# A change to a kernel

A Trainium2 kernel in Tile. Each change is traced through the code before it is run; then its result is given, and at the end why.

## The inputs

From the reference program:

~~~python
D_MODEL = 1024
BATCH = 1
SEQ = 256
DEPTH = 2
N_HEADS = 16
HEAD_DIM = D_MODEL // N_HEADS
D_FF = 4 * D_MODEL
N_MIXERS = 2
N_A_LAYERS = (DEPTH + 1) // 2
N_B_LAYERS = DEPTH // 2
NUM_BUCKETS = 32
MAX_DISTANCE = 128
MOBA_BLOCK = 256
MOBA_TOPK = 3
MOBA_Q_CHUNK = 64
DSA_Q_LORA = 256
DSA_KV_LORA = 256
IDX_HEADS = 8
IDX_DIM = 64
DSA_TOPK_MAX = 256
DSA_Q_CHUNK = 128
DSA_IN_DIM = DSA_Q_LORA + DSA_KV_LORA + IDX_DIM + IDX_HEADS
EPS = 1e-6
NEG = -1e30
kernel_name = "hybrid_moba_dsa_decoder"
_drawn_inputs = setup_inputs
def setup_inputs(seed: int = 0) -> dict:
    key = jax.random.key(seed)
    ks = jax.random.split(key, 20)
    D, H, Dh = D_MODEL, N_HEADS, HEAD_DIM
    nrm = lambda k, shape, s: jax.random.normal(k, shape, jnp.float32) * s
    gain = lambda k, shape: 1.0 + 0.05 * jax.random.normal(k, shape, jnp.float32)
    return {
        "x": nrm(ks[0], (BATCH, SEQ, D), 1.0),
        "rel_bias": nrm(ks[1], (NUM_BUCKETS, H), 0.2),
        "ln_attn": gain(ks[2], (DEPTH, D)),
        "ln_mlp": gain(ks[3], (DEPTH, D)),
        "moba_w_qkv": nrm(ks[4], (N_A_LAYERS, D, 3 * D), D ** -0.5),
        "moba_w_o": nrm(ks[5], (N_A_LAYERS, D, D), D ** -0.5),
        "dsa_w_in": nrm(ks[6], (N_B_LAYERS, D, DSA_IN_DIM), D ** -0.5),
        "dsa_g_q": gain(ks[7], (N_B_LAYERS, DSA_Q_LORA)),
        "dsa_g_kv": gain(ks[8], (N_B_LAYERS, DSA_KV_LORA)),
        "dsa_w_uq": nrm(ks[9], (N_B_LAYERS, DSA_Q_LORA, H * Dh), DSA_Q_LORA ** -0.5),
        "dsa_w_qi": nrm(ks[10], (N_B_LAYERS, DSA_Q_LORA, IDX_HEADS * IDX_DIM), DSA_Q_LORA ** -0.5),
        "dsa_w_uk": nrm(ks[11], (N_B_LAYERS, H, Dh, DSA_KV_LORA), DSA_KV_LORA ** -0.5),
        "dsa_w_uv": nrm(ks[12], (N_B_LAYERS, H, DSA_KV_LORA, Dh), DSA_KV_LORA ** -0.5),
        "dsa_w_o": nrm(ks[13], (N_B_LAYERS, H * Dh, D), (H * Dh) ** -0.5),
        "mlp_w_up": nrm(ks[14], (DEPTH, D, D_FF), D ** -0.5),
        "mlp_w_down": nrm(ks[15], (DEPTH, D_FF, D), 0.5 * D_FF ** -0.5),
        "final_norm": gain(ks[16], (D,)),
    }
def setup_inputs(seed=0):
    import zlib
    import numpy as np
    out = dict(_drawn_inputs(seed))
    spreads = {}
    factors = {'dsa_g_kv': 3.604}
    for name, (base, spread) in spreads.items():
        noise = np.random.default_rng([zlib.crc32(name.encode()), seed]).standard_normal(out[name].shape)
        drawn = base * np.exp(spread * noise) if base else spread * noise
        out[name] = __import__('jax').numpy.asarray(drawn.astype(out[name].dtype))
    for name, factor in factors.items():
        out[name] = (out[name] * factor).astype(out[name].dtype)
    return out
~~~

## The kernel

This version passes the check below.

~~~python
import math
from contextlib import ExitStack
import numpy as np
import concourse.bass as bass
import concourse.tile as tile
from concourse import mybir
from concourse._compat import with_exitstack
import concourse._compat as _compat
def _warn_once_fixed(msg, *args, **kwargs):
    kwargs.pop("level", None)
_compat.warn_once_per_call_stack = _warn_once_fixed
_compat.log.warn_once_per_call_stack = _warn_once_fixed
try:
    import concourse.bass as _b
    _b.log.warn_once_per_call_stack = _warn_once_fixed
except Exception:
    pass
F32 = mybir.dt.float32
F32R = mybir.dt.float32r
AF = mybir.ActivationFunctionType
OP = mybir.AluOpType
PSUM = bass.MemoryType.PSUM
DRAM = bass.MemoryType.DRAM
D = 1024
S = 256
H = 16
DH = 64
FF = 4096
NB = 32
MAXD = 128
CQ = 256
CKV = 256
IH = 8
ID = 64
CIN = CQ + CKV + ID + IH
TOPK = 64
EPS = 1e-6
NEG = -1e30
TAKEN = -3e38
BW = 384
KT = D // 128
NRAW = 2
NHL = 4
@with_exitstack
def decoder_kernel(ctx: ExitStack, tc: tile.TileContext, x, rel_bias, ln_attn, ln_mlp, moba_w_qkv, moba_w_o,
                   dsa_w_in, dsa_g_q, dsa_g_kv, dsa_w_uq, dsa_w_qi, dsa_w_uk, dsa_w_uv, dsa_w_o,
                   mlp_w_up, mlp_w_down, final_norm, onehot, future, ident_in, out):
    nc = tc.nc
    sb = ctx.enter_context(tc.tile_pool(name="sb", bufs=1))
    pp = ctx.enter_context(tc.tile_pool(name="pp", bufs=1, space=PSUM))
    dd = ctx.enter_context(tc.tile_pool(name="dd", bufs=1, space=DRAM))
    def view(t, off, ap):
        return bass.AP(tensor=t.tensor, offset=t.offset + off, ap=ap)
    ctx.enter_context(tc.manual_schedule())
    ALL = slice(None)
    QUARTERS = ((0, 0), (1, 0), (0, 1), (1, 1))
    def tok(t):
        return slice(t * 128, (t + 1) * 128)
    def half(hf):
        return slice(hf * 512, (hf + 1) * 512)
    def shaped(t, shape):
        if len(shape) == 2:
            return t
        names = " ".join(f"d{i}" for i in range(len(shape) - 1))
        return t.rearrange(f"p ({names}) -> p {names}", **{f"d{i}": n for i, n in enumerate(shape[1:])})
    def split(hi, lo, src, eng=None):
        nc.scalar.activation(hi, src, AF.Copy)
        (eng or nc.vector).tensor_tensor(lo, src, hi.bitcast(F32), op=OP.subtract)
    class Chunk:
        def __init__(self, shape, src, parts=4, whole=False, eng=None):
            self.shape, self.src, self.parts, self.whole, self.eng = shape, src, parts, whole, eng
            self.done = False
        def load(self, pieces=None):
            n = math.prod(self.shape[1:])
            self.raw = shaped(sb.tile([128, n], F32, name="raw", tag="raw", bufs=NRAW, padded_shape=[128, 2048]),
                              self.shape)
            n = self.shape[1] // len(self.src)
            for i, s in enumerate(self.src):
                nc.sync.dma_start(self.raw[:, i * n:(i + 1) * n], s)
        def pieces(self):
            if self.whole:
                return [lambda: None]
            n = math.prod(self.shape[1:])
            self.hl = tuple(shaped(sb.tile([128, n], F32R, name=nm, tag=nm, bufs=NHL, padded_shape=[128, 2048]),
                                   self.shape) for nm in ("wh", "wl"))
            n, m = self.shape[1], self.shape[2]
            if n % self.parts == 0:
                n //= self.parts
                cuts = [(ALL, slice(i * n, (i + 1) * n)) for i in range(self.parts)]
            else:
                k = self.parts // n
                cuts = [(ALL, i, slice(j * (m // k), (j + 1) * (m // k))) for i in range(n) for j in range(k)]
            return [lambda c=c: split(self.hl[0][c], self.hl[1][c], self.raw[c], self.eng) for c in cuts]
    chunks = []
    loaded, opened = [0], [0]
    pending = []
    def load_to(n):
        while loaded[0] < min(n, len(chunks)):
            chunks[loaded[0]].load()
            loaded[0] += 1
    def feed(n):
        for _ in range(n):
            if pending:
                pending.pop(0)[1]()
    def open_to(n):
        while opened[0] < min(n, len(chunks)):
            i = opened[0]
            if i >= NHL and not chunks[i - NHL].done:
                return
            ps = chunks[i].pieces()
            for k, p in enumerate(ps):
                last = k == len(ps) - 1 and not chunks[i].whole
                pending.append((i, lambda p=p, last=last, i=i: (p(), load_to(i + 1 + NRAW) if last else None)))
            opened[0] += 1
    def use(i, lazy=False):
        open_to(i + NHL)
        while pending and (not lazy or pending[0][0] <= i):
            feed(1)
        assert opened[0] > i
        return chunks[i].hl
    def finish(*ids):
        for i in ids:
            chunks[i].done = True
    def add(*a, **k):
        chunks.append(Chunk(*a, **k))
        return len(chunks) - 1
    def rows(w, r0, n=2, width=D, pitch=D, c0=0):
        return view(w, r0 * pitch + c0, [[pitch, 128], [128 * pitch, n], [1, width]])
    cV = [add([128, 2, D], [rows(moba_w_qkv, c * 256 + 128 * i, 1, D, 3 * D, 2 * D) for i in range(2)])
          for c in range(4)]
    cQK = [add([128, 2 * KT, 128], [rows(moba_w_qkv, 0, KT, 128, 3 * D, n * D + j * 128) for n in range(2)])
           for j in range(8)]
    cO0 = [add([128, 2, D], [rows(moba_w_o, c * 256)]) for c in range(4)]
    NU = FF // 256
    UK_STEP = 8
    def add_mlp(l):
        up, dn, uk = [], [], None
        for c in range(NU):
            up.append(add([128, KT, 256], [rows(mlp_w_up, l * D, KT, 256, FF, c * 256)]))
            if c > 1:
                dn.append(add([128, 2, D], [rows(mlp_w_down, l * FF + (c - 2) * 256)]))
            if l == 0 and c == UK_STEP:
                uk = add([128, 8, 256], [rows(dsa_w_uk, 0, 8, 256, 256)], whole=True)
        for c in (NU - 2, NU - 1):
            dn.append(add([128, 2, D], [rows(mlp_w_down, l * FF + c * 256)]))
        return up, dn, uk
    cUp0, cDn0, cUk = add_mlp(0)
    cInQ = add([128, KT, CQ], [rows(dsa_w_in, 0, KT, CQ, CIN, 0)])
    cIdx = add([128, KT, ID + IH], [rows(dsa_w_in, 0, KT, ID + IH, CIN, CQ + CKV)], parts=2)
    cQi = add([128, 2, IH * ID], [rows(dsa_w_qi, 0, 2, 512, 512)], parts=2)
    cInKV = add([128, KT, CKV], [rows(dsa_w_in, 0, KT, CKV, CIN, CQ)])
    cUv = add([128, 2, D], [view(dsa_w_uv, ck * 128 * DH, [[DH, 128], [CKV * DH, H], [1, DH]]) for ck in range(2)])
    cUq = add([128, 2, D], [rows(dsa_w_uq, 0)], eng=nc.gpsimd)
    cO1 = [add([128, 2, D], [rows(dsa_w_o, c * 256)]) for c in range(4)]
    cUp1, cDn1, _ = add_mlp(1)
    cFn = add([128, 1, D], [view(final_norm, 0, [[0, 128], [D, 1], [1, D]])], whole=True)
    X = [sb.tile([128, D], F32, name=f"x{t}") for t in range(2)]
    for hf in range(2):
        nc.sync.dma_start(X[0][:, half(hf)], view(x, hf * 512, [[D, 128], [1, 512]]))
    ident = sb.tile([128, 128], F32, name="ident")
    nc.scalar.dma_start(ident, ident_in)
    grow = sb.tile([16, 128], F32, name="grow")
    nc.scalar.dma_start(grow, view(ln_attn, 0, [[128, 16], [1, 128]]))
    load_to(1)
    nc.sync.dma_start(X[1], view(x, 128 * D, [[D, 128], [1, D]]))
    load_to(NRAW)
    grow2 = sb.tile([20, 128], F32, name="grow2")
    nc.scalar.dma_start(grow2[0:16], view(ln_mlp, 0, [[128, 16], [1, 128]]))
    nc.scalar.dma_start(grow2[16:18], view(dsa_g_q, 0, [[128, 2], [1, 128]]))
    nc.scalar.dma_start(grow2[18:20], view(dsa_g_kv, 0, [[128, 2], [1, 128]]))
    table = sb.tile([NB, H], F32, name="table")
    nc.scalar.dma_start(table, rel_bias)
    hot = sb.tile([NB, BW], F32, name="hot", tag="pa", bufs=2)
    nc.scalar.dma_start(hot, onehot)
    fut = sb.tile([H, BW], F32, name="fut", tag="pb", bufs=2)
    nc.scalar.dma_start(fut, future)
    half_neg = sb.tile([128, 1], F32, name="half_neg")
    nc.vector.memset(half_neg, -0.5)
    def mm3(out_ap, a, b, first, last):
        (ah, al), (bh, bl) = a, b
        nc.tensor.matmul(out_ap, ah, bh, start=first, stop=False)
        nc.tensor.matmul(out_ap, ah, bl, start=False, stop=False)
        nc.tensor.matmul(out_ap, al, bh, start=False, stop=last)
    def pair(t, *idx):
        return tuple(p[idx] for p in t)
    turn = [0]
    def psum(name, tag=None):
        if tag is None:
            tag = f"p{turn[0] % 4}"
            turn[0] += 1
        return pp.tile([128, 512], F32, name=name, tag=tag, bufs=4 if tag == "acc" else 1)
    gT = sb.tile([128, 36], F32, name="gT")
    xT = (sb.tile([128, KT, S], F32R, name="xTh"), sb.tile([128, KT, S], F32R, name="xTl"))
    va = (sb.tile([128, 2, D], F32R, name="vah"), sb.tile([128, 2, D], F32R, name="val"))
    vb = tuple(p.rearrange("p k s -> p (k s)").rearrange("p (a b) -> p a b", a=2) for p in xT)
    RS = [sb.tile([128, 2, S], F32, name=f"RS{i}") for i in range(2)]
    bias = sb.tile([128, H, 256], F32, name="bias")
    def sq_mean(src, n, col):
        junk = sb.tile([128, 512], F32, name="junk")
        nc.scalar.activation(junk[:, :src.shape[-1]], src, AF.Square, scale=n ** -0.5, accum_out=col)
    def rstd_of(cols, name):
        acc = cols[0]
        for i, c in enumerate(cols):
            nxt = sb.tile([128, 1], F32, name="ms", tag="ms", bufs=4)
            if i == 0:
                nc.vector.tensor_scalar(nxt, c, EPS, None, op0=OP.add)
            else:
                nc.vector.tensor_tensor(nxt, acc, c, op=OP.add)
            acc = nxt
        r = sb.tile([128, 1], F32, name=name, tag="rstd", bufs=8)
        nc.gpsimd.tensor_tensor(r, acc, half_neg, op=OP.pow)
        return r
    def gained(dst, src_ps, g):
        nc.scalar.activation(dst[0], src_ps, AF.Copy, scale=g)
        nc.vector.scalar_tensor_tensor(dst[1], src_ps, g, dst[0].bitcast(F32), op0=OP.mult, op1=OP.subtract)
    def turn_x(t, hf, gcol):
        ps = psum("xt_ps")
        for i in range(4):
            nc.tensor.transpose(ps[:, tok(i)], X[t][:, tok(4 * hf + i)], ident)
        for i in range(4):
            k = 4 * hf + i
            gained(pair(xT, ALL, k, tok(t)), ps[:, tok(i)], gT[:, gcol + k:gcol + k + 1])
    class Sums:
        def __init__(self):
            self.t = [sb.tile([128, 4], F32, name="ss", tag="ss", bufs=4) for _ in range(2)]
            self.n = [0, 0]
        def add(self, t, src):
            sq_mean(src, D, self.t[t][:, self.n[t]:self.n[t] + 1])
            self.n[t] += 1
        def rstd(self, t):
            return rstd_of([self.t[t][:, i:i + 1] for i in range(self.n[t])], "rx")
    def row_spread(dst, rs, scale=1.0):
        ps = psum("rs_ps")
        for t in range(2):
            nc.tensor.transpose(ps[:, tok(t)], rs[t][:, 0:1].to_broadcast([128, 128]), ident)
        nc.vector.tensor_scalar(dst, ps[:, :S], scale, None, op0=OP.mult)
    def v_store(v, t, hf, ps, r):
        nc.scalar.activation(v[0][:, t, half(hf)], ps, AF.Copy, scale=r)
        nc.vector.scalar_tensor_tensor(v[1][:, t, half(hf)], ps, r, v[0][:, t, half(hf)].bitcast(F32),
                                       op0=OP.mult, op1=OP.subtract)
    def qk_scale(ps, rs2):
        f = sb.tile([128, 2, S], F32, name="qk", tag="fA", bufs=2)
        nc.vector.tensor_tensor(f, ps.rearrange("p (a s) -> p a s", a=2), rs2, op=OP.mult)
        return f
    def qk_split(f, eng=None):
        t = (sb.tile([128, 2, S], F32R, name="qkh", tag="fB", bufs=3),
             sb.tile([128, 2, S], F32R, name="qkl", tag="fC", bufs=3))
        split(*t, f, eng)
        return t
    CS = (slice(0, 128), slice(128, 384))
    class Head:
        def __init__(self, h, mask=None):
            self.h, self.mask = h, mask
            self.rows = slice(h % 2 * 64, h % 2 * 64 + 64)
            self.b = (bias[:, h, 128:256], bias[:, h, 0:256])
        def masked(self):
            bm = sb.tile([128, BW], F32, name="bm", tag="bm", bufs=2)
            for t, c in enumerate(CS):
                nc.gpsimd.tensor_tensor(bm[:, c], self.b[t], self.mask[:, c], op=OP.add)
            self.b = (bm[:, CS[0]], bm[:, CS[1]])
        def logits(self, qk):
            r = self.rows
            lg = psum("lg", "p0")
            mm3(lg[:, 0:128], pair(qk, r, 0, tok(0)), pair(qk, r, 1, tok(0)), True, True)
            mm3(lg[:, 128:384], pair(qk, r, 0, tok(1)), pair(qk, r, 1), True, True)
            sneg = sb.tile([128, BW], F32, name="sneg", tag="pa", bufs=2)
            nmax = sb.tile([128, 2], F32, name="nmax", tag="nmax", bufs=4)
            self.sums = sb.tile([128, 2], F32, name="sums", tag="sums", bufs=4)
            self.p = sb.tile([128, BW], F32, name="p", tag="pb", bufs=2)
            for t, c in enumerate(CS):
                nc.vector.tensor_tensor_reduce(out=sneg[:, c], in0=lg[:, c], in1=self.b[t], scale=-1.0, scalar=3e38,
                                               op0=OP.add, op1=OP.min, accum_out=nmax[:, t:t + 1])
                nc.scalar.activation(self.p[:, c], sneg[:, c], AF.Exp, bias=nmax[:, t:t + 1], scale=-1.0,
                                     accum_out=self.sums[:, t:t + 1])
        def norm(self):
            rinv = sb.tile([128, 2], F32, name="rinv", tag="rinv", bufs=4)
            nc.vector.reciprocal(rinv, self.sums)
            self.pn = sb.tile([128, BW], F32, name="pn", tag="pc", bufs=2)
            for t, c in enumerate(CS):
                nc.gpsimd.tensor_scalar(self.pn[:, c], self.p[:, c], rinv[:, t:t + 1], None, op0=OP.mult)
        def turn(self):
            pt = psum("pt", "p1")
            for i in range(3):
                nc.tensor.transpose(pt[:, tok(i)], self.pn[:, tok(i)], ident)
            self.pT = (sb.tile([128, BW], F32R, name="pth", tag="pd", bufs=2),
                       sb.tile([128, BW], F32R, name="ptl", tag="pe", bufs=2))
            split(*self.pT, pt[:, :BW])
        def values(self, v, oT):
            h, r = self.h, self.rows
            po = psum("po", "p2")
            c = slice(h * 64, (h + 1) * 64)
            mm3(po[:64, 0:256], pair(v, ALL, 0, c), pair(self.pT, ALL, slice(0, 256)), True, False)
            mm3(po[:64, 128:256], pair(v, ALL, 1, c), pair(self.pT, ALL, slice(256, 384)), False, True)
            oh, ol = oT[h // 4]
            split(oh[r, h // 2 % 2], ol[r, h // 2 % 2], po[:64, 0:256])
    def new_oT():
        return [(sb.tile([128, 2, S], F32R, name="oh", tag="bh", bufs=4),
                 sb.tile([128, 2, S], F32R, name="ol", tag="bl", bufs=4)) for _ in range(4)]
    def row_unit(acc, lhs, w, i, t, c, first, last):
        hf = c.start // 512
        mm3(acc[t][hf][:, c.start - hf * 512:c.stop - hf * 512], pair(lhs, ALL, i, tok(t)), pair(w, ALL, i, c),
            first, last)
    def new_acc(name):
        return [[psum(name, "acc") for _ in range(2)] for _ in range(2)]
    def add_x(acc, t, c, sums):
        hf = c.start // 512
        nc.vector.tensor_tensor(X[t][:, c], acc[t][hf][:, c.start - hf * 512:c.stop - hf * 512], X[t][:, c], op=OP.add)
    def close_out(acc, todo, sums, gcol):
        for n, (t, hf) in enumerate(QUARTERS):
            for m, (lhs, w) in enumerate(todo):
                for i in range(2):
                    row_unit(acc, lhs, w, i, t, half(hf), False, m == 1 and i == 1)
            add_x(acc, t, half(hf), sums)
            if n:
                turn_x(*QUARTERS[n - 1], gcol)
            sums.add(t, X[t][:, half(hf)])
    def mlp(cUp, cDn, gcol, sums, side=None):
        rs = RS[0]
        def up_mm(ps, w, f, ks):
            for k in ks:
                mm3(ps, pair(w, ALL, k, tok(f)), pair(xT, ALL, k), k == 0, k == KT - 1)
        def act_r(r, ps):
            nc.vector.scalar_tensor_tensor(r, ps.rearrange("p (a s) -> p a s", s=S), 0.0,
                                           rs[:, 1:2].to_broadcast([128, r.shape[1], S]), op0=OP.max, op1=OP.mult)
        def new_r():
            return sb.tile([128, 2, S], F32, name="r", tag="fA", bufs=2)
        def act(r):
            h = sb.tile([128, 2, S], F32, name="h", tag="fB", bufs=3)
            nc.gpsimd.tensor_tensor(h, r, r, op=OP.mult)
            hh = sb.tile([128, 2, S], F32R, name="hh", tag="bh", bufs=4)
            hl = sb.tile([128, 2, S], F32R, name="hl", tag="bl", bufs=4)
            nc.scalar.activation(hh, r, AF.Square)
            feed(2)
            nc.vector.tensor_tensor(hl, h, hh.bitcast(F32), op=OP.subtract)
            return hh, hl
        w = use(cUp[0])
        ps = [psum("up"), psum("up")]
        up_mm(ps[0][:, :S], w, 0, range(4))
        turn_x(1, 1, gcol)
        up_mm(ps[1][:, :S], w, 1, range(4))
        rx = [sums.rstd(t) for t in range(2)]
        up_mm(ps[0][:, :S], w, 0, range(4, 8))
        row_spread(rs[:, 1], rx)
        up_mm(ps[1][:, :S], w, 1, range(4, 8))
        finish(cUp[0])
        r = new_r()
        for f in range(2):
            act_r(r[:, f:f + 1], ps[f][:, :S])
        hT = [act(r)]
        acc = None
        for c in range(1, NU):
            w = use(cUp[c])
            ps = psum("up")
            for f in range(2):
                up_mm(ps[:, f * S:(f + 1) * S], w, f, range(KT))
            finish(cUp[c])
            r = new_r()
            act_r(r, ps)
            open_to(cUp[c] + 1 + NHL)
            hT.append(act(r))
            feed(len(pending))
            if side and c == UK_STEP:
                side(0)
            if c >= 2:
                w = use(cDn[c - 2])
                if acc is None:
                    acc = new_acc("dn")
                for i in range(2):
                    for t, hf in QUARTERS:
                        row_unit(acc, hT[c - 2], w, i, t, half(hf), c == 2 and i == 0, False)
                finish(cDn[c - 2])
                if side and c == UK_STEP:
                    side(1)
        return acc, [(hT[NU - 2], use(cDn[NU - 2])), (hT[NU - 1], use(cDn[NU - 1]))]
    gains_ps = psum("gains_ps")
    nc.tensor.transpose(gains_ps[:, :16], grow, ident[:16, :16])
    nc.vector.tensor_copy(gT[:, :16], gains_ps[:, :16])
    open_to(1)
    turn_x(0, 0, 0)
    feed(2)
    turn_x(0, 1, 0)
    feed(2)
    acc = new_acc("v")
    def v_mm(c, t, w):
        for i in range(2):
            for hf in range(2):
                mm3(acc[t][hf], pair(xT, ALL, 2 * c + i, tok(t)), pair(w, ALL, i, half(hf)),
                    c == 0 and i == 0, c == 3 and i == 1)
    w = chunks[cV[0]].hl
    v_mm(0, 0, w)
    for hf in range(2):
        turn_x(1, hf, 0)
    v_mm(0, 1, w)
    finish(cV[0])
    open_to(2)
    feed(4)
    brow_ps = psum("brow_ps")
    nc.tensor.matmul(brow_ps[:H, :BW], table, hot, start=True, stop=True)
    brow = sb.tile([H, BW], F32, name="brow", tag="pb", bufs=2)
    nc.vector.tensor_tensor(brow, brow_ps[:H, :BW], fut, op=OP.add)
    gains_ps = psum("gains_ps")
    nc.tensor.transpose(gains_ps[:, 16:36], grow2, ident[:20, :20])
    nc.vector.tensor_copy(gT[:, 16:36], gains_ps[:, 16:36])
    skew = dd.tile([H, 128, BW], F32, name="skew")
    def skew_out(g):
        nc.sync.dma_start(view(skew, 4 * g * 128 * BW, [[128 * BW, 4], [BW, 128], [1, BW]]),
                          brow[4 * g:4 * g + 4, None, :].to_broadcast([4, 128, BW]))
    def skew_in(g):
        nc.sync.dma_start(bias[:, 4 * g:4 * g + 4],
                          view(skew, 127 + 4 * g * 128 * BW, [[BW - 1, 128], [128 * BW, 4], [1, 256]]))
    skew_out(0)
    sums = Sums()
    for c in range(1, 4):
        open_to(cV[c] + 2)
        feed(len(pending))
        w = chunks[cV[c]].hl
        for t in range(2):
            v_mm(c, t, w)
        finish(cV[c])
        if c == 1:
            skew_in(0)
            skew_out(1)
            for t in range(2):
                for hf in range(2):
                    sums.add(t, X[t][:, half(hf)])
            rx = [sums.rstd(t) for t in range(2)]
        if c == 2:
            skew_in(1)
            row_spread(RS[1][:, 1], rx)
            nc.vector.tensor_scalar(RS[1][:, 0], RS[1][:, 1], DH ** -0.5, None, op0=OP.mult)
    for t in range(2):
        for hf in range(2):
            v_store(va, t, hf, acc[t][hf], rx[t])
    open_to(cQK[0] + 3)
    oT = new_oT()
    qk, todo_split = {}, []
    def proj_units(j):
        state = {}
        def unit(n, hf):
            def go():
                w = use(cQK[j], lazy=True)
                if not state:
                    state["ps"] = psum("qk_ps", "p3" if j == 0 else "acc")
                for k in range(4 * hf, 4 * hf + 4):
                    mm3(state["ps"][:, n * 256:(n + 1) * 256], pair(w, ALL, n * KT + k), pair(xT, ALL, k),
                        k == 0, k == KT - 1)
                if n == 1 and hf == 1:
                    finish(cQK[j])
                    f = qk_scale(state["ps"], RS[1])
                    todo_split.append(lambda: qk.__setitem__(j, qk_split(f)))
            return go
        return [unit(n, hf) for n in range(2) for hf in range(2)]
    def o_units(c, ci, held):
        def unit(i, t, hf):
            def go():
                w = use(ci, lazy=True)
                if not held:
                    held.append(new_acc("o"))
                row_unit(held[0], oT[c], w, i, t, half(hf), c == 0 and i == 0, False)
                if i == 1 and (t, hf) == QUARTERS[-1]:
                    finish(ci)
            return go
        return [unit(i, t, hf) for i in range(2) for t, hf in QUARTERS]
    def both(us):
        return [lambda a=us[i], b=us[i + 1]: (a(), b()) for i in range(0, len(us), 2)]
    def run(units, n):
        for _ in range(n):
            if units:
                units.pop(0)()
    def splits():
        while todo_split:
            todo_split.pop(0)()
    units = []
    for j in range(8):
        units += proj_units(j)
    held = []
    for c in range(2):
        units += both(o_units(c, cO0[c], held))
    heads = [Head(h) for h in range(H)]
    run(units, 5)
    splits()
    run(units, 1)
    for i in range(H + 2):
        if i < H:
            heads[i].logits(qk[i // 2])
        splits()
        run(units, 1)
        if i < H:
            heads[i].norm()
        feed(1)
        if i >= 2:
            heads[i - 2].values(va, oT)
        run(units, 1)
        feed(1)
        if 0 < i <= H:
            heads[i - 1].turn()
        if i in (1, 3):
            skew_out((i + 3) // 2)
        if i in (2, 4):
            skew_in((i + 2) // 2)
    run(units, len(units))
    sums = Sums()
    close_out(held[0], [(oT[2], use(cO0[2])), (oT[3], use(cO0[3]))], sums, 16)
    finish(*cO0)
    def wuk_turn(ck):
        if ck == 0:
            use_raw(cUk)
        for q in range(2):
            tp = psum("wuk_ps")
            for i in range(4):
                nc.tensor.transpose(tp[:, tok(i)], chunks[cUk].raw[:, 4 * q + i, tok(ck)], ident)
            split(va[0][:, ck, half(q)], va[1][:, ck, half(q)], tp)
        if ck == 1:
            finish(cUk)
            load_to(cUk + 1 + NRAW)
    def use_raw(i):
        open_to(i + 1)
        while pending and pending[0][0] <= i:
            feed(1)
        assert opened[0] > i
    acc, todo = mlp(cUp0, cDn0, 16, sums, wuk_turn)
    sums = Sums()
    close_out(acc, todo, sums, 8)
    finish(cDn0[-2], cDn0[-1])
    w = use(cInQ)
    cps = [psum("cq_ps", "acc") for _ in range(2)]
    def in_mm(ps, w, t, hf):
        for k in range(4 * hf, 4 * hf + 4):
            mm3(ps[:, :256], pair(xT, ALL, k, tok(t)), pair(w, ALL, k), k == 0, k == KT - 1)
    cT = [(sb.tile([128, 2, S], F32R, name=f"c{n}h"), sb.tile([128, 2, S], F32R, name=f"c{n}l")) for n in range(2)]
    rc = [[None, None], [None, None]]
    def c_store(n, t, ps):
        c = sb.tile([128, 256], F32, name="c", tag="fA", bufs=2, padded_shape=[128, 512])
        nc.scalar.activation(c, ps[:, :256], AF.Copy, scale=rx[t])
        return c
    def c_turn(n, t, c):
        tp = psum("ct_ps")
        for i in range(2):
            nc.tensor.transpose(tp[:, tok(i)], c[:, tok(i)], ident)
        for i in range(2):
            gained(pair(cT[n], ALL, i, tok(t)), tp[:, tok(i)], gT[:, 32 + 2 * n + i:33 + 2 * n + i])
    def c_norm(n, t, c):
        col = sb.tile([128, 1], F32, name="ssc", tag="ssc", bufs=4)
        sq_mean(c, CQ, col)
        rc[n][t] = rstd_of([col], "rc")
    in_mm(cps[0], w, 0, 0)
    turn_x(1, 1, 8)
    in_mm(cps[1], w, 1, 0)
    rx = [sums.rstd(t) for t in range(2)]
    in_mm(cps[0], w, 0, 1)
    c0 = c_store(0, 0, cps[0])
    row_spread(RS[0][:, 1], rx)
    in_mm(cps[1], w, 1, 1)
    finish(cInQ)
    c1 = c_store(0, 1, cps[1])
    c_turn(0, 0, c0)
    wi = use(cIdx)
    ips = psum("i_ps", "acc")
    def idx_mm(ks):
        for k in ks:
            mm3(ips[:ID + IH, :S], pair(wi, ALL, k), pair(xT, ALL, k), k == 0, k == KT - 1)
    idx_mm(range(4))
    c_turn(0, 1, c1)
    c_norm(0, 0, c0)
    c_norm(0, 1, c1)
    idx_mm(range(4, 8))
    finish(cIdx)
    wqi = use(cQi)
    wkv = use(cInKV)
    kx = sb.tile([128, S], F32, name="kx", tag="pc", bufs=2, padded_shape=[128, BW])
    kxh = sb.tile([128, S], F32R, name="kxh")
    kxl = sb.tile([128, S], F32R, name="kxl")
    nc.vector.tensor_tensor(kx[:ID + IH], ips[:ID + IH, :S], RS[0][:ID + IH, 1], op=OP.mult)
    for b in (0, 64):
        split(kxh[b:b + 64], kxl[b:b + 64], kx[:64])
    qi = []
    for g in range(2):
        ps = psum("qi_ps", "acc")
        for f in range(2):
            for ck in range(2):
                mm3(ps[:, f * 256:(f + 1) * 256], pair(wqi, ALL, ck, tok(2 * g + f)), pair(cT[0], ALL, ck),
                    ck == 0, ck == 1)
        t = (sb.tile([128, 2, S], F32R, name="qih", tag="fB", bufs=3),
             sb.tile([128, 2, S], F32R, name="qil", tag="fC", bufs=3))
        split(*t, ps.rearrange("p (a s) -> p a s", a=2))
        qi.append(t)
    finish(cQi)
    kvps = [psum("ckv_ps", "acc") for _ in range(2)]
    tp = psum("wi_ps")
    for t in range(2):
        nc.tensor.transpose(tp[:, t * IH:(t + 1) * IH], kx[64:64 + IH, tok(t)], ident[64:64 + IH, 64:64 + IH])
    wix = sb.tile([128, 2, IH], F32, name="wix")
    for t in range(2):
        nc.vector.tensor_scalar(wix[:, t], tp[:, t * IH:(t + 1) * IH], rc[0][t], IH ** -0.5 * ID ** -0.5,
                                op0=OP.mult, op1=OP.mult)
    in_mm(kvps[0], wkv, 0, 0)
    score = sb.tile([128, BW], F32, name="score", tag="bm", bufs=2)
    nc.gpsimd.memset(score, 0.0)
    for t, c in enumerate(CS):
        nc.gpsimd.affine_select(score[:, c], score[:, c], pattern=[[-1, c.stop - c.start]], compare_op=OP.is_ge,
                                fill=NEG, base=128 * t, channel_multiplier=1)
    for h in range(IH):
        r = slice(h % 2 * 64, h % 2 * 64 + 64)
        ps = psum("sc_ps")
        for t, c in enumerate(CS):
            n = c.stop - c.start
            mm3(ps[:, c], pair(qi[h // 4], r, h // 2 % 2, tok(t)), (kxh[r, :n], kxl[r, :n]), True, True)
        rl = sb.tile([128, BW], F32, name="rl", tag="pa", bufs=2)
        nc.scalar.activation(rl, ps[:, :BW], AF.Relu)
        for t, c in enumerate(CS):
            nc.vector.scalar_tensor_tensor(score[:, c], rl[:, c], wix[:, t, h:h + 1], score[:, c],
                                           op0=OP.mult, op1=OP.add)
    work = sb.tile([128, BW], F32, name="work", tag="bm", bufs=2)
    mask = sb.tile([128, BW], F32, name="mask")
    found = [0]
    def search():
        src = work if found[0] else score
        tops = [sb.tile([128, 8], F32, name="top", tag="top", bufs=4) for _ in CS]
        for top, c in zip(tops, CS):
            nc.vector.max(out=top, in_=src[:, c])
        for top, c in zip(tops, CS):
            nc.vector.match_replace(out=work[:, c], in_to_replace=top, in_values=src[:, c], imm_value=TAKEN)
        found[0] += 1
    in_mm(kvps[0], wkv, 0, 1)
    ck0 = c_store(1, 0, kvps[0])
    search()
    search()
    in_mm(kvps[1], wkv, 1, 0)
    c_turn(1, 0, ck0)
    search()
    in_mm(kvps[1], wkv, 1, 1)
    finish(cInKV)
    ck1 = c_store(1, 1, kvps[1])
    c_norm(1, 0, ck0)
    search()
    wuv = use(cUv)
    acc = new_acc("v1")
    def v1_mm(t, hf):
        for ck in range(2):
            mm3(acc[t][hf], pair(cT[1], ALL, ck, tok(t)), pair(wuv, ALL, ck, half(hf)), ck == 0, ck == 1)
    v1_mm(0, 0)
    c_turn(1, 1, ck1)
    c_norm(1, 1, ck1)
    v1_mm(0, 1)
    search()
    v_store(vb, 0, 0, acc[0][0], rc[1][0])
    v1_mm(1, 0)
    search()
    v_store(vb, 0, 1, acc[0][1], rc[1][0])
    v1_mm(1, 1)
    finish(cUv)
    row_spread(RS[1][:, 0], rc[0], DH ** -0.5)
    row_spread(RS[1][:, 1], rc[1])
    search()
    v_store(vb, 1, 0, acc[1][0], rc[1][1])
    wuq = use(cUq, lazy=True)
    qk = {}
    def proj1(j):
        ps = psum("qk_ps", "p3")
        for n, w in ((0, wuq), (1, va)):
            for ck in range(2):
                mm3(ps[:, n * 256:(n + 1) * 256], pair(w, ALL, ck, tok(j)), pair(cT[n], ALL, ck), ck == 0, ck == 1)
        if j == 7:
            finish(cUq)
        return qk_scale(ps, RS[1])
    f = proj1(0)
    search()
    for t, c in enumerate(CS):
        nc.vector.tensor_scalar(mask[:, c], work[:, c], -2e38, NEG, op0=OP.is_gt, op1=OP.mult)
    qk[0] = qk_split(f)
    v_store(vb, 1, 1, acc[1][1], rc[1][1])
    heads = [Head(h, mask) for h in range(H)]
    heads[0].masked()
    f = proj1(1)
    qk[1] = qk_split(f)
    oT = new_oT()
    held = []
    o0, o1 = o_units(0, cO1[0], held), o_units(1, cO1[1], held)
    for i in range(H + 2):
        if i < H:
            heads[i].logits(qk[i // 2])
        f = None
        if i % 2 == 0 and i <= 10:
            f = proj1(i // 2 + 2)
        if i + 1 < H:
            heads[i + 1].masked()
        if i < H:
            heads[i].norm()
        if i >= 6:
            run(o0 if o0 else o1, 1)
        feed(1)
        if i >= 2:
            heads[i - 2].values(vb, oT)
        if f is not None:
            qk[i // 2 + 2] = qk_split(f)
        if i >= 6:
            run(o0 if o0 else (o1 if i >= 10 else []), 1)
        if 0 < i <= H:
            heads[i - 1].turn()
    run(o0, len(o0))
    run(o1, len(o1))
    sums = Sums()
    close_out(held[0], [(oT[2], use(cO1[2])), (oT[3], use(cO1[3]))], sums, 24)
    finish(*cO1)
    acc, todo = mlp(cUp1, cDn1, 24, sums)
    finish(cDn1[-2], cDn1[-1])
    use_raw(cFn)
    fn = chunks[cFn].raw
    sums = Sums()
    xf = sb.tile([128, 2, D], F32, name="xf", tag="raw", bufs=NRAW)
    for t, c in ((0, half(0)), (0, half(1)), (1, half(0)), (1, half(1))):
        for m, (lhs, w) in enumerate(todo):
            for i in range(2):
                row_unit(acc, lhs, w, i, t, c, False, m == 1 and i == 1)
        add_x(acc, t, c, sums)
        sums.add(t, X[t][:, c])
        nc.vector.tensor_tensor(xf[:, t, c], X[t][:, c], fn[:, 0, c], op=OP.mult)
        if c.stop == D:
            r = sums.rstd(t)
            y = [sb.tile([128, 512], F32, name="y", tag="fA", bufs=2) for _ in range(2)]
            nc.scalar.activation(y[0], xf[:, t, half(0)], AF.Copy, scale=r)
            nc.sync.dma_start(view(out, t * 128 * D, [[D, 128], [1, 512]]), y[0])
            nc.vector.tensor_scalar(y[1], xf[:, t, half(1)], r, None, op0=OP.mult)
            nc.sync.dma_start(view(out, t * 128 * D + 512, [[D, 128], [1, 512]]), y[1])
def _bias_constants():
    n = np.arange(256)
    nf = np.maximum(n, 1).astype(np.float32)
    large = 16 + (np.log(nf / np.float32(16)) / np.float32(math.log(MAXD / 16)) * np.float32(16)).astype(np.int32)
    bucket = np.where(n < 16, n, np.minimum(large, NB - 1))
    hot = np.zeros((NB, BW), np.float32)
    future = np.zeros((H, BW), np.float32)
    for u in range(BW):
        if u <= 255:
            hot[bucket[255 - u], u] = 1.0
        else:
            future[:, u] = NEG
    return hot, future
_INS = ["x", "rel_bias", "ln_attn", "ln_mlp", "moba_w_qkv", "moba_w_o", "dsa_w_in", "dsa_g_q", "dsa_g_kv", "dsa_w_uq",
        "dsa_w_qi", "dsa_w_uk", "dsa_w_uv", "dsa_w_o", "mlp_w_up", "mlp_w_down", "final_norm"]
def kernel(**inputs):
    import concourse.bacc as _bacc
    from concourse.bass_utils import run_bass_kernel_spmd as _run
    nc = _bacc.Bacc("TRN2", target_bir_lowering=False, num_devices=1)
    arrays, args = {}, []
    hot, future = _bias_constants()
    consts = {"onehot": hot, "future": future, "ident": np.eye(128, dtype=np.float32)}
    for name in _INS + list(consts):
        a = np.ascontiguousarray(inputs[name] if name in inputs else consts[name])
        arrays[f"in_{name}"] = a
        args.append(nc.dram_tensor(f"in_{name}", a.shape, mybir.dt.from_np(a.dtype), kind="ExternalInput").ap())
    out = nc.dram_tensor("out", (1, S, D), F32, kind="ExternalOutput").ap()
    with tile.TileContext(nc) as tc:
        decoder_kernel(tc, *args, out)
    r = _run(nc, [arrays], core_ids=[0])
    return r.results[0]["out"]
~~~

## The check

Each version is built for the chip and then run in the instruction-level simulator with its race detector on. The run must end, and the outputs must be finite and agree with the reference within bounds. A version can fail by a data race, a semaphore race, a deadlock, NaN or inf, wrong values, a read of memory that it has not written, or a refusal by the build. The simulator fills memory that was never written with NaN and refuses most reads of bytes that still belong to an earlier tile. Tile gives a tile its slot at its first write; tiles of one tag take their slots in the order in which the code first writes them, while other ready work may be reordered; a deadlock over slots is found when the kernel is built.

## Change 1, to the kernel above

~~~diff
--- before.py
+++ after.py
@@ -112,9 +112,9 @@
                 last = k == len(ps) - 1 and not chunks[i].whole
                 pending.append((i, lambda p=p, last=last, i=i: (p(), load_to(i + 1 + NRAW) if last else None)))
             opened[0] += 1
-    def use(i, lazy=False):
+    def use(i):
         open_to(i + NHL)
-        while pending and (not lazy or pending[0][0] <= i):
+        while pending and pending[0][0] <= i:
             feed(1)
         assert opened[0] > i
         return chunks[i].hl
@@ -149,7 +149,8 @@
     cIdx = add([128, KT, ID + IH], [rows(dsa_w_in, 0, KT, ID + IH, CIN, CQ + CKV)], parts=2)
     cQi = add([128, 2, IH * ID], [rows(dsa_w_qi, 0, 2, 512, 512)], parts=2)
     cInKV = add([128, KT, CKV], [rows(dsa_w_in, 0, KT, CKV, CIN, CQ)])
-    cUv = add([128, 2, D], [view(dsa_w_uv, ck * 128 * DH, [[DH, 128], [CKV * DH, H], [1, DH]]) for ck in range(2)])
+    cUv = add([128, 2, D], [view(dsa_w_uv, ck * 128 * DH, [[DH, 128], [CKV * DH, H], [1, DH]]) for ck in range(2)],
+              eng=nc.gpsimd)
     cUq = add([128, 2, D], [rows(dsa_w_uq, 0)], eng=nc.gpsimd)
     cO1 = [add([128, 2, D], [rows(dsa_w_o, c * 256)]) for c in range(4)]
     cUp1, cDn1, _ = add_mlp(1)
@@ -211,15 +212,16 @@
         nc.gpsimd.tensor_tensor(r, acc, half_neg, op=OP.pow)
         return r
     def gained(dst, src_ps, g):
-        nc.scalar.activation(dst[0], src_ps, AF.Copy, scale=g)
-        nc.vector.scalar_tensor_tensor(dst[1], src_ps, g, dst[0].bitcast(F32), op0=OP.mult, op1=OP.subtract)
+        n = g.shape[1]
+        f = sb.tile([128, n, 128], F32, name="xg", tag="fA", bufs=2, padded_shape=[128, 4, 128])
+        nc.vector.tensor_tensor(f, src_ps.rearrange("p (a b) -> p a b", b=128), g[:, :, None].to_broadcast([128, n, 128]),
+                                op=OP.mult)
+        split(*dst, f)
     def turn_x(t, hf, gcol):
         ps = psum("xt_ps")
         for i in range(4):
             nc.tensor.transpose(ps[:, tok(i)], X[t][:, tok(4 * hf + i)], ident)
-        for i in range(4):
-            k = 4 * hf + i
-            gained(pair(xT, ALL, k, tok(t)), ps[:, tok(i)], gT[:, gcol + k:gcol + k + 1])
+        gained(pair(xT, ALL, slice(4 * hf, 4 * hf + 4), tok(t)), ps, gT[:, gcol + 4 * hf:gcol + 4 * hf + 4])
     class Sums:
         def __init__(self):
             self.t = [sb.tile([128, 4], F32, name="ss", tag="ss", bufs=4) for _ in range(2)]
@@ -306,6 +308,7 @@
         hf = c.start // 512
         nc.vector.tensor_tensor(X[t][:, c], acc[t][hf][:, c.start - hf * 512:c.stop - hf * 512], X[t][:, c], op=OP.add)
     def close_out(acc, todo, sums, gcol):
+        open_to(len(chunks))
         for n, (t, hf) in enumerate(QUARTERS):
             for m, (lhs, w) in enumerate(todo):
                 for i in range(2):
@@ -314,6 +317,7 @@
             if n:
                 turn_x(*QUARTERS[n - 1], gcol)
             sums.add(t, X[t][:, half(hf)])
+            feed(2)
     def mlp(cUp, cDn, gcol, sums, side=None):
         rs = RS[0]
         def up_mm(ps, w, f, ks):
@@ -339,6 +343,8 @@
         turn_x(1, 1, gcol)
         up_mm(ps[1][:, :S], w, 1, range(4))
         rx = [sums.rstd(t) for t in range(2)]
+        open_to(len(chunks))
+        feed(4)
         up_mm(ps[0][:, :S], w, 0, range(4, 8))
         row_spread(rs[:, 1], rx)
         up_mm(ps[1][:, :S], w, 1, range(4, 8))
@@ -350,6 +356,7 @@
         acc = None
         for c in range(1, NU):
             w = use(cUp[c])
+            feed(len(pending))
             ps = psum("up")
             for f in range(2):
                 up_mm(ps[:, f * S:(f + 1) * S], w, f, range(KT))
@@ -363,6 +370,7 @@
                 side(0)
             if c >= 2:
                 w = use(cDn[c - 2])
+                feed(len(pending))
                 if acc is None:
                     acc = new_acc("dn")
                 for i in range(2):
@@ -438,7 +446,7 @@
         state = {}
         def unit(n, hf):
             def go():
-                w = use(cQK[j], lazy=True)
+                w = use(cQK[j])
                 if not state:
                     state["ps"] = psum("qk_ps", "p3" if j == 0 else "acc")
                 for k in range(4 * hf, 4 * hf + 4):
@@ -453,7 +461,7 @@
     def o_units(c, ci, held):
         def unit(i, t, hf):
             def go():
-                w = use(ci, lazy=True)
+                w = use(ci)
                 if not held:
                     held.append(new_acc("o"))
                 row_unit(held[0], oT[c], w, i, t, half(hf), c == 0 and i == 0, False)
@@ -537,8 +545,7 @@
         tp = psum("ct_ps")
         for i in range(2):
             nc.tensor.transpose(tp[:, tok(i)], c[:, tok(i)], ident)
-        for i in range(2):
-            gained(pair(cT[n], ALL, i, tok(t)), tp[:, tok(i)], gT[:, 32 + 2 * n + i:33 + 2 * n + i])
+        gained(pair(cT[n], ALL, ALL, tok(t)), tp[:, :256], gT[:, 32 + 2 * n:34 + 2 * n])
     def c_norm(n, t, c):
         col = sb.tile([128, 1], F32, name="ssc", tag="ssc", bufs=4)
         sq_mean(c, CQ, col)
@@ -549,12 +556,16 @@
     rx = [sums.rstd(t) for t in range(2)]
     in_mm(cps[0], w, 0, 1)
     c0 = c_store(0, 0, cps[0])
+    open_to(len(chunks))
+    feed(2)
     row_spread(RS[0][:, 1], rx)
     in_mm(cps[1], w, 1, 1)
     finish(cInQ)
     c1 = c_store(0, 1, cps[1])
     c_turn(0, 0, c0)
     wi = use(cIdx)
+    open_to(len(chunks))
+    feed(2)
     ips = psum("i_ps", "acc")
     def idx_mm(ks):
         for k in ks:
@@ -563,10 +574,12 @@
     c_turn(0, 1, c1)
     c_norm(0, 0, c0)
     c_norm(0, 1, c1)
+    feed(2)
     idx_mm(range(4, 8))
     finish(cIdx)
     wqi = use(cQi)
     wkv = use(cInKV)
+    open_to(len(chunks))
     kx = sb.tile([128, S], F32, name="kx", tag="pc", bufs=2, padded_shape=[128, BW])
     kxh = sb.tile([128, S], F32R, name="kxh")
     kxl = sb.tile([128, S], F32R, name="kxl")
@@ -585,6 +598,7 @@
         split(*t, ps.rearrange("p (a s) -> p a s", a=2))
         qi.append(t)
     finish(cQi)
+    feed(4)
     kvps = [psum("ckv_ps", "acc") for _ in range(2)]
     tp = psum("wi_ps")
     for t in range(2):
@@ -625,6 +639,7 @@
     ck0 = c_store(1, 0, kvps[0])
     search()
     search()
+    feed(4)
     in_mm(kvps[1], wkv, 1, 0)
     c_turn(1, 0, ck0)
     search()
@@ -653,7 +668,7 @@
     row_spread(RS[1][:, 1], rc[1])
     search()
     v_store(vb, 1, 0, acc[1][0], rc[1][1])
-    wuq = use(cUq, lazy=True)
+    wuq = use(cUq)
     qk = {}
     def proj1(j):
         ps = psum("qk_ps", "p3")
~~~

### Trace

1. The hunks, in order.
 - `use` loses `lazy`; it feeds only pieces with index ≤ i.
 - `cUv` gets `eng=nc.gpsimd`, which affects its `wl` writes.
 - `gained` now takes a group: a new tile `xg`, tag `fA` (bufs=2), then `split` into `xT` or `cT`. `turn_x` makes one call with n=4.
 - `close_out`, `mlp` and the DSA section gain `open_to(len(chunks))` and `feed(k)`, touching tags `wh`, `wl` and `raw`.
 - `mlp` adds `feed(len(pending))` after each `use`.
 - The two unit makers and `cUq` drop `lazy=True`.
 - `c_turn` makes one `gained` call with n=2.

2. Does the new `use` still deliver its chunk? The loop `while pending and pending[0][0] <= i` drains a FIFO whose indices increase, so all pieces of chunk i are written before the return. Opening is guarded by `if i >= NHL and not chunks[i - NHL].done: return`. For `cInKV` the chunk four earlier is `cDn0[15]`, finished after `close_out`. For `cUv` it is `cInQ`, and for `cUq` it is `cIdx`; both are finished before the `open_to` that follows `wkv`. For `cDn[15]` it is `cDn[12]`, finished in the c=14 trip. For `cO1[3]` it is `cUq`, finished at j=7. The asserts hold.

3. Can an early `open_to(len(chunks))` take a weight slot still in use? It stops at the first chunk whose fourth predecessor is unfinished. In `close_out` of layer 0 the chunks `cO0[2]` and `cO0[3]` are unfinished, so their successors by four stay closed. The `raw` loads still follow the last piece of each chunk through `load_to(i + 1 + NRAW)`. Around `cUk`, the whole chunk holds one `raw` slot and the other circulates as each chunk's splits finish. Nothing is overwritten early here.

4. `cUv` on GpSimd: `split` copies `raw` to `hi` on ScalarE, then GpSimd subtracts `hi` from `raw` into `wl`. All three are in SBUF, so the Trainium skill's ban on GpSimd touching PSUM (PSUM page) is not met. The piece shape is one of two rows by half of 1024, cut four ways as before.

5. Operands of the new `gained`. `ps` is [128,512], rearranged to [128,4,128]; `g` is `gT` [128,4] broadcast to [128,4,128]. VectorE thus reads one PSUM input and one SBUF input, inside the limit of one PSUM tensor that the skill's PSUM page gives. `f` is fp32 in SBUF; `dst` is [128,4,128] of `xT`. For `c_turn`, `tp[:, :256]` becomes [128,2,128], matching `cT[n][:, :, tok(t)]` and `gT[:, 32+2n:34+2n]`. The gain columns 0..35 were filled by the two `gains_ps` copies. Arithmetic: hi is the rounded product and lo the remainder, so values agree with the earlier form.

6. Who else holds `fA` while `turn_x` runs? At start nobody. After attention, every `qk_scale` tile has passed `qk_split`. After an MLP loop, each `r` has been read by `act`. In `mlp`, `turn_x(1, 1, gcol)` comes before `new_r()`. Two slots suffice there, as each `xg` has only its two split readers.

7. `fA` in the DSA input section, in writing order: `xg` of `turn_x(1, 1, 8)`, `c0` from `c_store(0, 0, cps[0])`, `c1` from `c_store(0, 1, cps[1])`, then `xg` of `c_turn(0, 0, c0)`. When this last `xg` is to be written, is a slot free? `c0` and `c1` hold both. `c0` is read by the two transposes in `c_turn` and again by `c_norm(0, 0, c0)`, through `nc.scalar.activation(junk..., src, AF.Square...)`. `c1` is still to be read by `c_turn(0, 1, c1)` and `c_norm(0, 1, c1)`. In the earlier code `c_turn` allocated no `fA` tile, so two slots were enough.

8. Following the wait. The VectorE multiply that first writes `xg` needs the release of `c0` or `c1`. Release of `c0` needs the ScalarE Square of `c_norm(0, 0, c0)`. Ahead of that Square, in code order on ScalarE, is `split(*dst, f)`'s `nc.scalar.activation(hi, src, AF.Copy)`, which reads `xg`. The skill's PSUM page calls the ScalarE queue strict FIFO. So Copy waits for the multiply, the multiply waits for the Square, and the Square stands behind the Copy. Releasing `c1` instead needs its Square, which is later still. With code order kept this is a cycle.

9. Could reordering break it? The Square depends only on `c0`, `junk` and a fresh `ssc` column; none of these needs `xg`. A scheduler that lifts ready ScalarE work past the blocked Copy could issue it first, freeing `c0`. The kernel enters `tc.manual_schedule()`, whose name and the hand-interleaved code point to keeping code order per engine. The printed lines do not define it, and the Trainium skill does not say, so this remains the uncertainty.

10. The KV half: `ck0`, its `xg`, `ck1`, then the second `xg`. `ck1` can take the first `xg`'s slot once its split ends; `c_norm(1, 0, ck0)` precedes `c_turn(1, 1, ck1)`, so the second `xg` finds `ck0`'s slot. That sequence closes if any freed slot may be taken.

11. `feed(2)` near `idx_mm` writes pieces of `cQi`; `feed(4)` after `finish(cQi)` writes `cUv`. Both use `wh`/`wl` slots of finished chunks, first written in FIFO order. No hazard was found.

12. Weighing: data, shapes and engine legality hold, and no read precedes its write. The one serious fault is the third simultaneous demand on the two-slot `fA` tag in `c_turn(0, 0, c0)`, while `c0` and `c1` both await their Squares behind the Copy of `xg`. If code order is kept on ScalarE, the build should meet a slot deadlock before any simulation. A pass depends on the Square being lifted ahead. The forecast is deadlock.

Verdict before the run: it deadlocks (chance of passing: 33 in 100).

### Result

The version deadlocked.

~~~text
DeadlockException: Deadlock detected!
Tile xg_3572 (needed by I-3573, InstTensorTensor from kernel.py::217) is waiting for a slot of tag 'fA' of pool 'sb' (bufs=2); all of that tag's slots are held by c_3542, c_3567.
Tile raw_3620 (needed by I-3621, InstDMACopy from kernel.py::79) is waiting for a slot of tag 'raw' (without tag= or offset=, a tile's tag is its name) of pool 'sb' (bufs=2); all of that tag's slots are held by raw_3401, raw_3548.
If the tiles on a line above must be live at the same time, raise bufs= for their tag or give some of them another tag.
  line 767, in kernel: with tile.TileContext(nc) as tc:
~~~

## Trying a fix

Steps 7 and 8 found it: xg_3572, written by I-3573, waits for 'fA', held by c_3542 (c0) and c_3567 (c1). raw_3620 waits downstream: ScalarE copies stand behind the blocked Copy. The repair puts c0's Square before that Copy, needing no extra space.

~~~diff
--- before.py
+++ after.py
@@ -563,4 +563,5 @@
     finish(cInQ)
     c1 = c_store(0, 1, cps[1])
+    c_norm(0, 0, c0)
     c_turn(0, 0, c0)
     wi = use(cIdx)
@@ -573,5 +574,4 @@
     idx_mm(range(4))
     c_turn(0, 1, c1)
-    c_norm(0, 0, c0)
     c_norm(0, 1, c1)
     feed(2)
~~~

With c0's Square and transposes ahead of the first `xg`, that tile takes c0's slot; the second takes the slot which the first leaves after its split, while c1 waits for its own Square. Tile counts and the order of `ssc`, `ms` and `rstd` writes stay the same. The remaining risk is a later slot wait or hazard in the KV half or the fed weights, which the build had not reached. A pass is likely. Chance of passing: 85 in 100.

The patched version passed the check.

The run confirms that the moved Square ends the stall and that the KV half, which the build had not reached, also finds its slots; the patched version was not run on a chip. The patch cures the fault and keeps all of change 1. The move is one cure, not the only one: the message names two others, a larger `bufs` or another tag. No other place needs mending.

## Why change 1 failed

A tile's first write waits for a slot of its tag, and a slot is free once the last use of its holder is done. On an engine that keeps code order, for at least one slot of the tag, that last use must not stand behind work that needs the new tile. The rule comes from the message and from the code's order under `tc.manual_schedule()`.

Before the change, `c_turn` read PSUM directly through `gained` and wrote no `fA` tile, so the Squares could follow it safely.

On a chip. The build stops while the instructions are being ordered, so no program exists and nothing reaches a chip.

The trace in hindsight. Steps 7 and 8 decided it. The result settles the doubt in step 9, which rested on the unprinted behaviour of `tc.manual_schedule()`: the Square was not lifted ahead. The pass of the patched version bears out step 10: the KV sequence closes with two slots.

The chunks stand in the order `cDn0[15]`, `cInQ`, `cIdx`, `cQi`, `cInKV`, `cUv`, `cUq`.

Two details are false, and neither bears on the verdict. In step 1, `feed(len(pending))` does not follow each `use` in `mlp`: only the two inside its loop get it. In step 11, the two `feed(2)` calls around `idx_mm` write pieces of `cInKV`; the two pieces of `cQi` are written by the `feed(2)` after `c_store(0, 0, cps[0])`. The slots of `cInKV` come from the finished `cDn0[15]`, so the finding of no hazard there stands.

To carry over. When a helper gains a tile on an existing tag, list that tag's tiles at every call site in first-write order, and check that at least one slot comes free without its holder's last use having to wait, on its own in-order engine or through others, for work that needs the new tile.
